# A change to a kernel

A Trainium2 kernel in Tile. Each change is traced through the code before it is run; then its result is given, and at the end why.

## The inputs

From the reference program:

~~~python
D_MODEL = 1024
BATCH = 1
SEQ = 256
DEPTH = 1
GRID_W = 64
CTX_LEN = 256
N_MIXERS = 2
N_CONV_LAYERS = (DEPTH + N_MIXERS - 1) // N_MIXERS
N_DELTA_LAYERS = DEPTH // N_MIXERS
CONV_WIDTH = 31
DN_HEADS = 8
DN_HEAD_DIM = D_MODEL // DN_HEADS
DN_SHORT_CONV = 5
DN_CHUNK = 64
N_DIRS = 2
DN_QKV = 3 * D_MODEL
DN_IN = 4 * D_MODEL + 2 * N_DIRS * DN_HEADS
FFN_HIDDEN = 4 * D_MODEL
EPS = 1e-6
DEPTH_2 = 2
BLOCK_Q = 128
MLA_HEADS = 6
MLA_Q_LORA = 384
MLA_KV_LORA = 256
MLA_NOPE = 64
MLA_ROPE = 32
MLA_V = 64
ROPE_THETA = 10000.0
DSA_HEADS = 5
DSA_DIM = 64
IDX_HEADS = 8
IDX_DIM = 64
DSA_TOPK = 256
SB_HEADS = 5
SB_DIM = 64
REL_BUCKETS = 32
REL_MAX_DIST = 128
D_FF = -(-8 * D_MODEL // (3 * 256)) * 256
PLE_DIM = 256
MIX_WIDTH = MLA_HEADS * MLA_V + DSA_HEADS * DSA_DIM + SB_HEADS * SB_DIM
D_IN = sum(IN_SPLITS)
_drawn_inputs = setup_inputs
def setup_inputs(seed=0):
    out = dict(first_inputs(seed))
    for name, value in second_inputs(seed + 1).items():
        if name != "x":
            out[name + "_2"] = value
    return out
def setup_inputs(seed=0):
    import zlib
    import numpy as np
    out = dict(_drawn_inputs(seed))
    spreads = {}
    factors = {'norm1_g': 5.307,
     'norm2_g': 3.363,
     'conv_b_pw1': 5.529,
     'conv_b_dw': 3.539,
     'conv_ln_g': 4.745,
     'conv_ln_b': 5.328,
     'conv_b_pw2': 4.036,
     'mla_q_norm_2': 7.229,
     'mla_kv_norm_2': 3.897,
     'ple_norm_2': 4.545}
    for name, (base, spread) in spreads.items():
        noise = np.random.default_rng([zlib.crc32(name.encode()), seed]).standard_normal(out[name].shape)
        drawn = base * np.exp(spread * noise) if base else spread * noise
        out[name] = __import__('jax').numpy.asarray(drawn.astype(out[name].dtype))
    for name, factor in factors.items():
        out[name] = (out[name] * factor).astype(out[name].dtype)
    return out
~~~

## The kernel

This version passes the check below. Parts that the changes do not touch are left out, as marked.

~~~python
import math
from contextlib import ExitStack
import numpy as np
import concourse.bass as bass
import concourse.tile as tile
from concourse import mybir
from concourse._compat import with_exitstack
F32 = mybir.dt.float32
F32R = mybir.dt.float32r
AF = mybir.ActivationFunctionType
ALU = mybir.AluOpType
AX = mybir.AxisListType
P = 128
T = 256
D = 1024
KB = D // P
TAPS = 31
SEG = 64
NSEG = T // SEG
PADW = SEG + TAPS - 1
NHID = 4096 // P
NFF = 2816 // P
# ... lines 23 to 29 stand in the diff
LAYERS = 2
CONV_DVE = [0, 2, 3, 5, 6]
CONV_POOL = [1, 4]
CONV_PE = [(7, TAPS), (6, 21)]
CONV_TAKEN = {k: n for k, n in CONV_PE if n < TAPS}
_QUARTERS = [(piece, c, kh) for piece in (4, 3, 2, 5) for c in range(2) for kh in range(2)]
PW1_MODS = {2 * n + 1: _QUARTERS[n] for n in range(8)}
CONV_MODS = _QUARTERS[8:14]
def _plan():
    plan = []
    def mod(piece, c, kh):
        plan.append((("mod", piece, c, kh), 2048, False))
    def mats(name, layer, n):
        for i in range(n):
            plan.append(((name, layer, i), 1024, True))
    for piece, c in ((1, 0), (0, 0), (1, 1), (0, 1)):
        for kh in range(2):
            mod(piece, c, kh)
    for i in range(16):
        plan.append((("pw1", 0, i), 1024, True))
        if i in PW1_MODS:
            mod(*PW1_MODS[i])
    for q in CONV_MODS + _QUARTERS[14:]:
        mod(*q)
    mats("pw2", 0, 8)
    for half in range(2):
        mats("w1", half, 16)
        mats("w2", half, 16)
# ... lines 58 to 69 stand in the diff
        mats("dn", l, 22)
        mats("pg", l, 8)
    return plan
def _groups(plan):
    groups, i = [], 0
    while i < len(plan):
        n = 1
        if plan[i][2] and i + 1 < len(plan) and plan[i + 1][2] and plan[i][1] + plan[i + 1][1] <= 2048:
            n = 2
        groups.append(list(range(i, i + n)))
        i += n
    return groups
PLAN = _plan()
GROUPS = _groups(PLAN)
_OFF = np.concatenate([[0], np.cumsum([384, 256, 32, 320, 64, 64, 512, 64, 8, 320, 320, 320])])
CQ, CKV, KR, DQ, DK, DV, IQ, IK, IW, SQ, SK, SV = [int(o) for o in _OFF[:-1]]
# ... lines 86 to 100 stand in the diff
def _uq_cols():
    cols = []
    for h in range(6):
        b = 96 * h
        cols += _r(b, 96) + _r(b + 80, 16) + _r(b + 64, 16)
    return cols
UQ_COLS = _uq_cols()
UK_COLS = [128 * h + i for h in range(6) for i in range(64)]
UV_COLS = [128 * h + 64 + i for h in range(6) for i in range(64)]
def _rows(w):
    k, m = w.shape
    return w.reshape(k // P, P, m).transpose(1, 0, 2)
def _tiled(w):
    k, m = w.shape
    return w.reshape(k // P, P, m // P, P).transpose(1, 2, 0, 3).reshape(P, -1)
# ... lines 116 to 121 left out
def _flat_stream(a):
    parts = {}
    def cut(name, l, arr, width):
        for i in range(arr.shape[1] // width):
            parts[(name, l, i)] = arr[:, i * width : (i + 1) * width]
# ... lines 127 to 132 left out
    pw1 = a["conv_w_pw1"][0].reshape(D, 2, KB, P)[:, ::-1].transpose(0, 2, 1, 3).reshape(D, 2 * D)
    cut("pw1", 0, _tiled(pw1), 1024)
    cut("pw2", 0, _mixed(a["conv_w_pw2"][0], PW2_EARLY, PW2_LATE), 1024)
    for half in range(2):
        w1 = a["mlp_w1"][0][:, half * 2048 : (half + 1) * 2048]
        if half == 0:
            w1 = np.concatenate([_mixed(w1[:, :D], ALL_K, []), _tiled(w1[:, D:])], axis=1)
        else:
            w1 = _tiled(w1)
        cut("w1", half, w1, 1024)
        cut("w2", half, _tiled(a["mlp_w2"][0][half * 2048 : (half + 1) * 2048]), 1024)
# ... lines 144 to 151 stand in the diff
        cut("ukv", l, both, 768)
        cut("pp", l, _tiled(a["w_ple_proj_2"][l]), 1024)
        cut("wo", l, _mixed(a["w_o_2"][l], WO_EARLY, WO_LATE), 1024)
        gu = np.stack([_tiled(a["w_gate_2"][l]).reshape(P, NFF, 1024), _tiled(a["w_up_2"][l]).reshape(P, NFF, 1024)], axis=2)
        cut("gu", l, gu.reshape(P, -1), 1024)
        cut("dn", l, _tiled(a["w_down_2"][l]), 1024)
        cut("pg", l, _tiled(a["w_ple_gate_2"][l]), 1024)
    out = []
    for g in GROUPS:
        blk = np.concatenate([parts[PLAN[i][0]] for i in g], axis=1)
        assert blk.shape == (P, sum(PLAN[i][1] for i in g))
        out.append(np.ascontiguousarray(blk).reshape(-1))
    return np.concatenate(out)
def _vec_layout():
    off, pos = {}, 0
    for name, n in (
        ("c", 8), ("b_mod", 48), ("norm1_g", 8), ("norm2_g", 8), ("final_g", 8), ("b_pw1", 16),
        ("b_dw", 8), ("ln_g", 8), ("ln_b", 8), ("b_pw2", 8), ("attn_norm", 16), ("ffn_norm", 16),
        ("ple_norm", 16), ("final_norm", 8), ("q_norm", 6), ("kv_norm", 4), ("rel", 5), ("w_dw", 8 * TAPS),
# ... lines 171 to 175 left out
def _vectors(a):
# ... lines 177 to 182 left out
    got = {
        "c": cols(a["c"]), "b_mod": cols(a["b_mod"]), "norm1_g": cols(a["norm1_g"]),
        "norm2_g": cols(a["norm2_g"]), "final_g": cols(a["final_g"]), "b_pw1": cols(a["conv_b_pw1"]),
# ... lines 186 to 188 left out
        "q_norm": cols(a["mla_q_norm_2"]), "kv_norm": cols(a["mla_kv_norm_2"]), "rel": rel, "w_dw": wdw,
# ... lines 190 to 192 left out
def _const_layout():
    off, pos = {}, 0
    for name, n in (
        ("ident", 128), ("ones", 128), ("ntri", 128), ("nones", 128), ("strict", 128), ("sneg", 128),
        ("cmask", 384), ("cs", 256), ("hot", 384),
# ... lines 198 to 202 left out
def _constants():
# ... lines 204 to 211 left out
    cmask = np.concatenate([diag, np.zeros((P, P)), diag], axis=1)
# ... lines 213 to 222 left out
    got = {
        "ident": ident, "ones": ones, "ntri": ntri, "nones": -ones, "strict": strict, "sneg": sneg,
        "cmask": cmask, "cs": cs, "hot": hot,
# ... lines 226 to 228 left out
class Weights:
    def __init__(self, nc, raw_pool, split_pool, stream, whole):
# ... lines 231 to 235 left out
        for g, idx in enumerate(GROUPS):
            self.goff.append(off)
# ... lines 238 to 242 left out
        self.raw = {}
# ... lines 244 to 247 left out
        self.at = 0
        self.paused = False
    def _raw(self, i):
        g, pos = self.group_of[i]
        if g not in self.raw:
            w = sum(PLAN[j][1] for j in GROUPS[g])
            if PLAN[i][2] or i < 8:
                t = self.raw_pool.tile([P, 2048], F32, tag="raw", name=f"raw{g}")
# ... lines 256 to 261 left out
    def load(self, upto):
        while self.next_load <= min(upto, len(PLAN) - 1):
            self.parts[self.next_load] = self._raw(self.next_load)
            self.next_load += 1
    def hi(self, upto):
        self.load(upto)
        while self.next_split <= min(upto, len(PLAN) - 1):
            i = self.next_split
            if PLAN[i][2]:
                raw = self.parts.pop(i)
                hi = self.split_pool.tile([P, 1024], F32R, tag="hi", name=f"hi{i}")
                self.nc.scalar.copy(hi[:, : PLAN[i][1]], raw)
                self.half[i] = (raw, hi)
            self.next_split += 1
    def rest(self, upto):
        for i in sorted(self.half):
            if i <= upto:
                raw, hi = self.half.pop(i)
                w = PLAN[i][1]
                lo = self.split_pool.tile([P, 1024], F32R, tag="lo", name=f"lo{i}")
                self.nc.vector.tensor_sub(lo[:, :w], raw, hi[:, :w])
                self.parts[i] = (hi, lo)
    def _look(self, i):
        n = LOOK
        while n and i + 1 < self.limit:
# ... lines 287 to 289 left out
    def ahead(self, hi=False):
        if self.paused:
            return
        if hi:
            self.hi(self._look(self.at - 1))
        self.rest(self._look(self.at - 1))
    def get(self, key):
        i = self.at
        assert PLAN[i][0] == key, (PLAN[i][0], key)
        if self.paused and PLAN[i][2]:
            assert i in self.parts
        elif PLAN[i][2]:
            self.hi(self._look(i))
            self.rest(i)
        else:
            self.load(i + (4 if PLAN[i - 1][0][0] == "mod" and i > 8 else LOOK))
        self.at += 1
        return self.parts.pop(i)
@with_exitstack
def tile_conformer_then_mixer(ctx: ExitStack, tc: tile.TileContext, stream, xT, pT, vec, con, out):
# ... lines 310 to 312 left out
    rawp = ctx.enter_context(tc.tile_pool(name="rawp", bufs=3))
    spp = ctx.enter_context(tc.tile_pool(name="spp", bufs=LOOK + 1))
    xsp = ctx.enter_context(tc.tile_pool(name="xsp", bufs=2))
    tp = ctx.enter_context(tc.tile_pool(name="tp", bufs=2))
    big = ctx.enter_context(tc.tile_pool(name="big", bufs=1))
    dram = ctx.enter_context(tc.tile_pool(name="dram", bufs=1, space=bass.MemoryType.DRAM))
    pp_ = ctx.enter_context(tc.tile_pool(name="pp_", bufs=8, space=bass.MemoryType.PSUM))
    def bank(name):
        return pp_.tile([P, 512], F32, tag="b", name=name)
# ... lines 322 to 328 left out
    def whole(g):
        n = len(wholes)
        wholes.append(g)
        if n % 5 >= 2 and n >= 8:
            return rawp.tile([P, 2048], F32, tag="raw", name=f"raw{g}")
        if (n + (n < 8)) % 2 == 0:
            return cp.tile([P, 2048], F32, tag="pp", name=f"raw{g}")
        return xsp.tile([P, 2048], F32, tag="cx", name=f"raw{g}", bufs=1)
    W = Weights(nc, rawp, spp, stream, whole)
    W.limit = [key for key, _, _ in PLAN].index(("pw2", 0, 0))
    def V(name, i=0, n=None):
        off, cnt = VEC[name]
        return vecs[:, off + i : off + i + (n if n is not None else cnt - i)]
    def C(name):
        off, cnt = CON[name]
        return cons[:, off : off + cnt]
    ident, ones = C("ident"), C("ones")
    epst = cp.tile([P, 1], F32, name="epst")
    nc.vector.memset(epst, EPS)
    bg = []
    def slot():
        for g in list(bg):
            try:
                next(g)
            except StopIteration:
                bg.remove(g)
    def drain():
        while bg:
            slot()
    def ln_exp():
        nc.scalar.preload_act_table_set("natural_log_exp_and_others")
    def rsqrt_(dst, src, scale):
        n = src.shape[0]
        nc.scalar.activation(dst, src, AF.Ln, bias=epst[:n], scale=scale)
        nc.scalar.activation(dst, dst, AF.Exp, scale=-0.5)
    def split(xs, k, src):
        nc.scalar.copy(xs[:, k, :T], src)
        nc.vector.tensor_sub(xs[:, k, T:], src, xs[:, k, :T])
    def split_scaled(xs, k, src, g):
        nc.scalar.activation(xs[:, k, :T], src, AF.Copy, scale=g)
        nc.vector.scalar_tensor_tensor(xs[:, k, T:], src, g, xs[:, k, :T], ALU.mult, ALU.subtract)
    def square_add(acc, src, first, scale=None, tag="sq"):
        if first:
            if scale is None:
                nc.scalar.activation(acc, src, AF.Square)
            else:
                nc.scalar.activation(acc, src, AF.Square, scale=scale)
            return
        s = tp.tile([P, T], F32, tag="sq", name="sq", bufs=2)
        if scale is None:
            nc.scalar.activation(s, src, AF.Square)
        else:
            nc.scalar.activation(s, src, AF.Square, scale=scale)
        nc.gpsimd.tensor_add(acc, acc, s)
    def col_sum(src):
        ps = bank("cs_ps")
        nc.tensor.matmul(ps[:, :T], ones, src, start=True, stop=True)
        return ps[:, :T]
    def sum_split(acc, last):
        ps = bank("cs_ps")
# ... lines 389 to 391 left out
    def tok_sum(src):
        ps = bank("ts_ps")
        for t in range(2):
            nc.tensor.matmul(ps[:, t : t + 1], src[:, t * P : (t + 1) * P], ones[:, 0:1], start=True, stop=True)
        return ps[:, :2]
    def mm3(ps, hi, lo, xs, k, first, last):
        nc.tensor.matmul(ps, hi, xs[:, k, :T], start=first, stop=False)
        nc.tensor.matmul(ps, lo, xs[:, k, :T], start=False, stop=False)
        nc.tensor.matmul(ps, hi, xs[:, k, T:], start=False, stop=last)
    def gemm(name, l, n_chunks, xs, nk, evac, m0=0, i0=0, per=1024, after=None):
        state = {"m": m0, "k": 0, "ps": None}
        due = []
        for i in range(n_chunks):
            hi, lo = W.get((name, l, i0 + i))
            done = []
            for b in range(per // P):
                if state["k"] == 0:
                    state["ps"] = bank("g_ps")[:, :T]
                k = state["k"]
                s = slice(b * P, (b + 1) * P)
                mm3(state["ps"], hi[:, s], lo[:, s], xs, k, k == 0, k == nk - 1)
                state["k"] += 1
                if state["k"] == nk:
                    done.append((state["m"], state["ps"]))
                    state["m"] += 1
                    state["k"] = 0
            for d in due:
                evac(*d)
            due = done
            if i == n_chunks - 1:
                for d in due:
                    evac(*d)
            W.ahead()
            slot()
            if after is not None:
                after(i)
    class Mixed:
        def __init__(self, name, l, xs, early, late, evac):
            self.name, self.l, self.xs, self.early, self.late, self.evac = name, l, xs, early, late, evac
# ... lines 431 to 434 left out
        def _mm(self, hi, lo, b, m, k, first, last):
            ps, s, xs = self.out(m), slice(b * P, (b + 1) * P), self.xs
            kw = dict(skip_group_check=True)
            nc.tensor.matmul(ps, hi[:, s], xs[:, k, :T], start=first and m < 4, stop=False, **kw)
            nc.tensor.matmul(ps, lo[:, s], xs[:, k, :T], start=False, stop=False, **kw)
            nc.tensor.matmul(ps, hi[:, s], xs[:, k, T:], start=False, stop=last, **kw)
        def step(self):
            if self.banks is None:
                self.banks = [bank("mx_ps") for _ in range(4)]
            hi, lo = W.get((self.name, self.l, self.i))
            k = self.early[self.i]
            last = self.i == len(self.early) - 1 and not self.late
            for m in range(8):
                self._mm(hi, lo, m, m, k, self.i == 0, last)
            W.ahead()
            self.i += 1
        def finish(self):
            nl, b = len(self.late), 0
            for m in range(8):
                for j, k in enumerate(self.late):
                    if b % 8 == 0:
                        hi, lo = W.get((self.name, self.l, self.i))
                        self.i += 1
                    self._mm(hi, lo, b % 8, m, k, False, j == nl - 1)
                    b += 1
                self.evac(m, self.out(m))
                if m < KB - 2:
                    W.ahead()
    cz = cp.tile([P, KB, 32], F32, name="cz")
    nc.vector.memset(cz, 0.0)
    nc.scalar.activation(cz[:, :, 0], V("c"), AF.Silu)
# ... lines 466 to 504 left out
    xs = xsp.tile([P, KB, 512], F32R, tag="xs", name="xs_h1")
    diag_b = xsp.tile([P, KB, 512], F32, tag="xs", name="diag_b").rearrange("p k (j c) -> p (k j) c", c=P)
# ... lines 507 to 580 left out
        while k in CONV_TAKEN and k not in part_of:
# ... lines 582 to 591 left out
    def convs_pool():
        for k in CONV_POOL:
            while k not in glu:
                yield
            even, odd = cb[:, k, :], tp.tile([P, T], F32, tag="odd", name="odd", bufs=1)
            sums, moved = (even, odd), shift[0] is not None
            for j in range(TAPS):
                src = upad[:, k, :, j : j + SEG]
                if j == 0:
                    nc.scalar.activation(seg(even), src, AF.Identity, bias=V("b_dw", k, 1), scale=tap(k, j))
                elif j == 1 and not moved:
                    nc.scalar.activation(seg(odd), src, AF.Copy, scale=tap(k, j))
                else:
                    t = tp.tile([P, T], F32, tag="t384", name="product", bufs=6)
                    nc.scalar.activation(seg(t), src, AF.Copy, scale=tap(k, j))
                    if j == 1:
                        nc.gpsimd.tensor_tensor(odd, t, shift[0], ALU.subtract)
                    else:
                        nc.gpsimd.tensor_tensor(sums[j % 2], sums[j % 2], t, ALU.add)
                if j % 3 == 2:
                    yield
            nc.gpsimd.tensor_tensor(even, even, odd, ALU.add)
            bg.append(ln_sums(k, None if moved else nc.gpsimd))
            yield
    def conv_pe(k, n):
        ps = bank("conv_ps")[:, :T]
        for j in range(n):
            nc.tensor.matmul(ps, diag(k, j), upad[:, k, :, j : j + SEG], start=(j == 0), stop=(j == n - 1))
            if j % 4 == 3:
                yield
        if n < TAPS:
            part_of[k] = ps
        else:
            yield
            yield
            nc.vector.scalar_tensor_tensor(cb[:, k, :], ps, V("b_dw", k, 1), shift[0], ALU.add, ALU.subtract)
            bg.append(ln_sums(k, None))
    stat = bank("ln_ps")
    def ln_sums(k, eng):
        if eng is not None:
            while shift[0] is None and k != CONV_DVE[0]:
                yield
            if shift[0] is None:
                yield
                ps = col_sum(cb[:, k, :])
                yield
                shift[0] = tp.tile([P, T], F32, tag="mu", name="shift", bufs=1)
                nc.scalar.activation(shift[0], ps, AF.Copy, scale=1.0 / P)
            yield
            eng.tensor_tensor(cb[:, k, :], cb[:, k, :], shift[0], ALU.subtract)
            yield
        s = tp.tile([P, T], F32, tag="sq", name="sq", bufs=2)
        nc.scalar.activation(s, cb[:, k, :], AF.Square)
        yield
# ... lines 646 to 650 left out
    def ev_pw1(m, ps):
        k, gate = m // 2, m % 2 == 0
        if gate:
            sg = tp.tile([P, T], F32, tag="t256", name="sg", bufs=6)
            nc.scalar.activation(sg, ps, AF.Sigmoid, bias=V("b_pw1", KB + k, 1))
            sgs[k] = sg
        else:
            nc.vector.scalar_tensor_tensor(
                upad[:, k, :, TAPS // 2 : TAPS // 2 + SEG], seg(ps), V("b_pw1", k, 1), seg(sgs[k]), ALU.add, ALU.mult
            )
            glu.add(k)
# ... lines 662 to 664 left out
    bg.append(convs_dve())
    bg.append(convs_pool())
    gemm("pw1", 0, 16, xs, KB, ev_pw1, after=after_pw1)
# ... lines 668 to 673 left out
    for k, n in CONV_PE:
        for _ in conv_pe(k, n):
            slot()
# ... lines 677 to 680 left out
    W.limit = len(PLAN)
    first = W.at + 2
    W.hi(first + 1)
    W.load(first + 3)
    nc.sync.dma_start(cons[:, 256:], con[:, 256:])
    drain()
    W.rest(first)
# ... lines 688 to 690 left out
    nc.vector.tensor_scalar(mu, stat[:, :T], 1.0 / D, None, ALU.mult)
    m2 = tp.tile([P, T], F32, tag="t256", name="m2", bufs=6)
    nc.scalar.activation(m2, stat[:, :T], AF.Square, scale=1.0 / D)
    nc.vector.scalar_tensor_tensor(m2, stat[:, T:], 1.0 / D, m2, ALU.mult, ALU.subtract)
    rstd = tp.tile([P, T], F32, tag="rbc", name="rstd")
    rsqrt_(rstd, m2, 1.0)
    W.rest(first + 1)
    mod_add(2, 0, 24)
    nc.vector.scalar_tensor_tensor(G2, mods[:, 4, :], 1.0, V("norm2_g"), ALU.add, ALU.mult)
    nc.vector.tensor_mul(gb, mods[:, 2, :], V("b_pw2"))
    for k in range(KB):
        nc.gpsimd.tensor_scalar(h[:, k, :], h[:, k, :], gb[:, k : k + 1], None, ALU.add)
    nc.scalar.preload_act_table_set("silu_and_others")
    xs = xsp.tile([P, KB, 512], F32R, tag="xs", name="xs_ln")
# ... lines 705 to 707 left out
    def ev_pw2(m, ps):
        nc.vector.scalar_tensor_tensor(h[:, m, :], ps, mods[:, 2, m : m + 1], h[:, m, :], ALU.mult, ALU.add)
# ... lines 710 to 714 left out
        if m < KB - 2:
            nc.scalar.activation(hg[:, m, :], h[:, m, :], AF.Copy, scale=G2[:, m : m + 1])
        else:
            nc.vector.tensor_scalar_mul(hg[:, m, :], h[:, m, :], G2[:, m : m + 1])
    pw2 = Mixed("pw2", 0, xs, PW2_EARLY, PW2_LATE, ev_pw2)
# ... lines 720 to 724 left out
    def ln_act(k):
        t = normed[k] = tp.tile([P, T], F32, tag="t256", name="lnx", bufs=6)
        nc.scalar.activation(t, cb[:, k, :], AF.Silu, scale=V("ln_g", k, 1), bias=V("ln_b", k, 1))
# ... lines 728 to 730 left out
    for k in range(KB + 2):
# ... lines 732 to 737 left out
        if 0 < k <= KB:
            split(xs, k - 1, normed[k - 1])
        if k == 1:
            W.hi(first + 2)
            W.rest(first + 2)
        if k > 1:
            slot()
        W.paused = True
        if k - 2 in PW2_EARLY:
            pw2.step()
        W.paused = False
        if k in (4, 6):
            W.hi(W.at + k // 2 - 2)
            W.rest(W.at + k // 2 - 2)
# ... lines 752 to 755 left out
    rsqrt_(rbc, sum_split(accA, sq_last[0]), 1.0 / D)
    xs = xsp.tile([P, KB, 512], F32R, tag="xs", name="xs_h2")
# ... lines 758 to 760 left out
    def bias_tiles():
        for hh in range(5):
            relb = tp.tile([32, P], F32, tag="relb", name="relb", bufs=1)
            nc.vector.tensor_copy(relb, V("rel", hh, 1)[:32].to_broadcast([32, P]))
            yield
            ps = bank("rel_ps")
            nc.tensor.matmul(ps[:, :384], relb, C("hot")[:32], start=True, stop=True)
            yield
            rs = tp.tile([P, 384], F32, tag="t384", name="relrow", bufs=6)
            nc.scalar.copy(rs, ps[:, :384])
            nc.gpsimd.dma_start(skew[hh, :P], rs)
            flat = skew[hh].rearrange("p c -> (p c)")
            for c0, base, n in ((0, 255, 128), (128, 127, 256)):
                src = flat[base : base + P * 383].rearrange("(p c) -> p c", c=383)[:, :n]
                nc.gpsimd.dma_start(biasr[:, hh, c0 : c0 + n], src)
            yield
    squares = {}
    def w1_square(m, ps):
        a = squares[m] = tp.tile([P, T], F32, tag="t256", name="actv", bufs=6)
# ... lines 780 to 786 left out
    xh2 = xs
    mod_add(5, 0, 8)
    w1a = Mixed("w1", 0, xh2, ALL_K, [], None)
    first = W.at
    W.rest(first + 1)
# ... lines 792 to 794 left out
    W.paused = True
    for k in range(KB + 1):
# ... lines 797 to 800 left out
        if k > 0:
            nc.vector.scalar_tensor_tensor(
                xh2[:, k - 1, T:], hg[:, k - 1, :], mods[:, 3, k - 1 : k], xh2[:, k - 1, :T], ALU.add, ALU.subtract
# ... lines 804 to 808 left out
        if k > 1:
            W.hi(first + k)
            W.rest(first + k)
    W.paused = False
    W.ahead(hi=True)
    order = [0, 4, 1, 5, 2, 6, 3, 7]
    w1_square(0, w1a.out(0))
    for i, m in enumerate(order):
# ... lines 817 to 819 left out
    gemm("w1", 0, 8, xh2, KB, ev_w1, m0=8, i0=8, after=lambda i: bg.append(bias_tiles()) if i == 2 else None)
    def ev_w2a(m, ps):
        nc.vector.scalar_tensor_tensor(h[:, m, :], ps, mods[:, 5, m : m + 1], h[:, m, :], ALU.mult, ALU.add)
    gemm("w2", 0, 16, act, 16, ev_w2a)
    bigt = big.tile([P, BIG], F32R, tag="big", name="big2")
    act = act_of["act"] = bigt[:, : 16 * 512].rearrange("p (k t) -> p k t", k=16)
    gemm("w1", 1, 16, xh2, KB, ev_w1)
# ... lines 827 to 829 left out
    nc.vector.tensor_mul(fa, V("final_g"), V("attn_norm", 0, KB))
    xs = xsp.tile([P, KB, 512], F32R, tag="xs", name="xs_l0")
    def ev_w2(m, ps):
        nc.vector.scalar_tensor_tensor(h[:, m, :], ps, mods[:, 5, m : m + 1], h[:, m, :], ALU.mult, ALU.add)
        split_scaled(xs, m, h[:, m, :], fa[:, m : m + 1])
        square_add(accA, h[:, m, :], m == 0)
        square_add(accB, h[:, m, :], m == 0, scale=V("final_g", m, 1))
    gemm("w2", 1, 16, act, 16, ev_w2)
    def layer(l, xs, accA, accB):
# ... lines 839 to 843 left out
        def carve(n):
            s = slice(pos[0], pos[0] + n)
# ... lines 846 to 850 left out
        proj = carve(14 * T).rearrange("p (m t) -> p m t", m=14)
        cx = xsp.tile([P, 5, 512], F32R, tag="cx", name="cx", bufs=1)
        qT = carve(6 * T).rearrange("p (m t) -> p m t", m=6)
        kT = carve(6 * T).rearrange("p (m t) -> p m t", m=6)
        mv = carve(2 * 384).rearrange("p (t c) -> p t c", t=2)
        bn = carve(5 * 384).rearrange("p (m t) -> p m t", m=5)
        isc = carve(384)
        wk = carve(384)
        mix = xsp.tile([P, KB, 512], F32R, tag="xs", name=f"mix{l}")
        rr = tp.tile([P, T], F32, tag="rbc", name="rr")
        rt = tp.tile([P, 2], F32, tag="rt", name="rt")
        r1 = None if accB is None else tp.tile([P, T], F32, tag="r1", name="r1", bufs=1)
        def token_scales():
            ln_exp()
            if accB is None:
                sums = col_sum(accA), tok_sum(accA)
                yield
                rsqrt_(rr, sums[0], 1.0 / D)
                rsqrt_(rt, sums[1], 1.0 / D)
# ... lines 870 to 872 left out
            for dst, one, fn in ((rr, r1, col_sum), (rt, r1t, tok_sum)):
                t = tp.tile(list(dst.shape), F32, tag="rtmp%d" % dst.shape[1], name="rtmp", bufs=1)
                todo.append((dst, one, t, fn(accA), fn(accB)))
            yield
            for dst, one, t, sA, sB in todo:
                rsqrt_(one, sA, 1.0 / D)
            yield
            for dst, one, t, sA, sB in todo:
                nc.vector.tensor_tensor(t, sB, one, ALU.mult)
                nc.vector.tensor_tensor(t, t, one, ALU.mult)
                rsqrt_(dst, t, 1.0 / D)
                nc.vector.tensor_tensor(dst, dst, one, ALU.mult)
        vps = []
        for t in range(2):
            vps.append(bank("v_ps"))
        for i in range(4):
            hi, lo = W.get(("v", l, i))
            for j in range(2):
                k = 2 * i + j
                s = slice(j * VW, (j + 1) * VW)
                for t in range(2):
                    xh = xs[:, k, t * P : (t + 1) * P]
                    xl = xs[:, k, T + t * P : T + (t + 1) * P]
                    nc.tensor.matmul(vps[t][:, :VW], xh, hi[:, s], start=(k == 0), stop=False)
                    nc.tensor.matmul(vps[t][:, :VW], xh, lo[:, s], start=False, stop=False)
                    nc.tensor.matmul(vps[t][:, :VW], xl, hi[:, s], start=False, stop=(k == KB - 1))
            W.ahead()
            if i == 0:
                bg.append(token_scales())
            slot()
        while bg:
            slot()
        for t in range(2):
            nc.scalar.activation(v[:, t, :], vps[t][:, :384], AF.Copy, scale=rt[:, t : t + 1])
            nc.vector.tensor_scalar(
                iw[:, t, :], vps[t][:, 384:VW], rt[:, t : t + 1], 8.0 ** -0.5, ALU.mult, ALU.mult
            )
# ... lines 910 to 919 stand in the diff
                split_scaled(cx, m, t, g)
                if m < 3:
# ... lines 922 to 964 stand in the diff
                nc.scalar.activation(rl, ps[:, :384], AF.Relu, scale=0.125)
                for t, s in ((0, slice(0, 128)), (1, slice(128, 384))):
                    w = iw[:, t, hh : hh + 1]
                    if hh == 0:
                        nc.vector.tensor_scalar_mul(isc[:, s], rl[:, s], w)
                    else:
                        nc.vector.scalar_tensor_tensor(isc[:, s], rl[:, s], w, isc[:, s], ALU.mult, ALU.add)
            yield
            cm = C("cmask")
            nc.vector.tensor_add(isc, isc, cm)
            m8 = tp.tile([P, 2, 8], F32, tag="m8", name="m8", bufs=1)
            for it in range(8):
                for t, s in ((0, slice(0, 128)), (1, slice(128, 384))):
# ... lines 978 to 991 stand in the diff
                o_ps[0] = bank("o_ps")[:, :T]
            o = o_ps[0]
            nc.tensor.matmul(o[b : b + 64, 0:256], vt(0), pT_[:, 0:256], start=True, stop=True)
            nc.tensor.matmul(o[b : b + 64, 128:256], vt(1), pT_[:, 256:384], start=False, stop=True, skip_group_check=True)
            if g % 2 == 1:
                split(mix, g // 2, o)
                mixed.add(g // 2)
        o_ps = [None]
        def soft_head(g, qh, kh, mask, scale, vt):
            ps = bank("s_ps")
            nc.tensor.matmul(ps[:, 0:128], qh[:, 0:128], kh[:, 0:128], start=True, stop=True)
# ... lines 1003 to 1005 left out
            for t, s in ((0, slice(0, 128)), (1, slice(128, 384))):
                nc.vector.tensor_tensor_reduce(
                    pr[:, s], ps[:, s], mask[:, s], 1.0, -3.0e38, ALU.add, ALU.max, mx[:, t : t + 1]
                )
            nc.vector.tensor_scalar_mul(mx[:, 2:4], mx[:, 0:2], -scale)
            for t, s in ((0, slice(0, 128)), (1, slice(128, 384))):
                nc.scalar.activation(
                    pr[:, s], pr[:, s], AF.Exp, bias=mx[:, 2 + t : 3 + t], scale=scale, accum_out=mx[:, 4 + t : 5 + t]
                )
            nc.vector.reciprocal(mx[:, 6:8], mx[:, 4:6])
# ... lines 1016 to 1021 stand in the diff
            pts = tp.tile([P, 384], F32, tag="t384", name="pts", bufs=6)
            nc.scalar.copy(pts, pt[:, :384])
            yield
            value_out(g, vt, pts)
        def stick_head(g, qh, kh, vt):
            ps = bank("z_ps")
            nc.tensor.matmul(ps[:, 0:256], kh[:, 0:128], qh, start=True, stop=True)
            nc.tensor.matmul(ps[:, 256:384], kh[:, 128:256], qh[:, 128:256], start=False, stop=True, skip_group_check=True)
            sp = tp.tile([P, 384], F32, tag="t384", name="sp", bufs=6)
            z = ps[:, :384]
            nc.scalar.activation(sp, z, AF.Abs)
            nc.scalar.activation(sp, sp, AF.Exp, scale=-1.0)
            nc.scalar.activation(sp, sp, AF.Ln, bias=1.0)
            nc.vector.scalar_tensor_tensor(sp, z, 0.0, sp, ALU.max, ALU.add)
            nc.vector.tensor_mul(sp[:, 0:128], sp[:, 0:128], C("strict"))
            nc.vector.tensor_mul(sp[:, 256:384], sp[:, 256:384], C("strict"))
            yield
            kw = dict(start=False, stop=True, skip_group_check=True)
            nc.tensor.matmul(ps[:, 0:256], C("ntri"), sp[:, 0:256], **kw)
            nc.tensor.matmul(ps[:, 128:256], C("nones"), sp[:, 256:384], **kw)
            nc.tensor.matmul(ps[:, 256:384], C("ntri"), sp[:, 256:384], **kw)
            w = tp.tile([P, 384], F32, tag="t384", name="sw", bufs=6)
            nc.vector.tensor_add(ps[:, 0:128], ps[:, 0:128], C("sneg"))
            nc.vector.tensor_add(ps[:, 256:384], ps[:, 256:384], C("sneg"))
# ... lines 1046 to 1052 stand in the diff
                for g in list(live):
                    try:
                        next(g)
                    except StopIteration:
                        live.remove(g)
                if queue:
                    g = queue.pop(0)()
# ... lines 1060 to 1068 stand in the diff
                11 + hh, proj[b : b + 64, a, :], proj[b : b + 64, c, :], lambda kt: v[:, kt, 64 * hh : 64 * hh + 64]
# ... lines 1070 to 1076 stand in the diff
            a, b = dq_at[hh]
            return lambda: soft_head(
# ... lines 1079 to 1110 stand in the diff
        for t in range(2):
            ps = bank("uv_ps")[:, :384]
            for k in range(2):
                s = slice(k * 384, (k + 1) * 384)
                xh = cx[:, 3 + k, t * P : (t + 1) * P]
                xl = cx[:, 3 + k, T + t * P : T + (t + 1) * P]
# ... lines 1117 to 1142 stand in the diff
        def ev_o(m, ps):
            nc.vector.tensor_add(h[:, m, :], ps, h[:, m, :])
            split_scaled(xf, m, h[:, m, :], V("ffn_norm", KB * l + m, 1))
            square_add(accF, h[:, m, :], m == 0)
        wo = Mixed("wo", l, mix, WO_EARLY, WO_LATE, ev_o)
        for k in WO_EARLY:
            while k not in mixed:
                slot()
            wo.step()
            slot()
        drain()
# ... lines 1154 to 1157 left out
        rsqrt_(rf, col_sum(accF), 1.0 / D)
        sgf = {}
        def ev_gu(m, ps):
            k = m // 2
            if m % 2 == 0:
                sg = tp.tile([P, T], F32, tag="t256", name="sgf", bufs=6)
# ... lines 1164 to 1166 left out
            else:
                t = tp.tile([P, T], F32, tag="t256", name="upv", bufs=6)
# ... lines 1169 to 1171 left out
        gemm("gu", l, 44, xf, KB, ev_gu)
        accP = tp.tile([P, T], F32, tag="accA", name="accP")
        xg = xsp.tile([P, KB, 512], F32R, tag="xs", name=f"xg{l}")
        def ev_dn(m, ps):
            nc.vector.tensor_add(h[:, m, :], ps, h[:, m, :])
            split_scaled(xg, m, h[:, m, :], V("ple_norm", KB * l + m, 1))
            square_add(accP, h[:, m, :], m == 0)
        gemm("dn", l, 22, act, NFF, ev_dn)
        ln_exp()
        rp = tp.tile([P, T], F32, tag="rbc", name="rp")
        rsqrt_(rp, col_sum(accP), 1.0 / D)
        accN = tp.tile([P, T], F32, tag="accB", name="accN")
        xnext = None if last else xsp.tile([P, KB, 512], F32R, tag="xs", name=f"xn{l}")
        def ev_pg(m, ps):
            t = tp.tile([P, T], F32, tag="t256", name="plg", bufs=6)
# ... lines 1187 to 1190 left out
            if not last:
                split_scaled(xnext, m, h[:, m, :], V("attn_norm", KB * (l + 1) + m, 1))
            square_add(accN, h[:, m, :], m == 0)
        gemm("pg", l, 8, xg, KB, ev_pg)
        return xnext, accN, None
    state = (xs, accA, accB)
# ... lines 1197 to 1200 left out
    rsqrt_(rn, col_sum(state[1]), 1.0 / D)
    for k in range(KB):
        nc.vector.scalar_tensor_tensor(h[:, k, :], h[:, k, :], V("final_norm", k, 1), rn, ALU.mult, ALU.mult)
# ... lines 1204 to 1224 left out
~~~

## The check

Each version is built for the chip and then run in the instruction-level simulator with its race detector on. The run must end, and the outputs must be finite and agree with the reference within bounds. A version can fail by a data race, a semaphore race, a deadlock, NaN or inf, wrong values, a read of memory that it has not written, or a refusal by the build. The simulator fills memory that was never written with NaN and refuses most reads of bytes that still belong to an earlier tile. Tile gives a tile its slot at its first write; tiles of one tag take their slots in the order in which the code first writes them, while other ready work may be reordered; a deadlock over slots is found when the kernel is built.

## Change 1, to the kernel above

~~~diff
--- before.py
+++ after.py
@@ -23,7 +23,7 @@
 BIG = NFF * 512
 ALL_K = list(range(KB))
 PW2_EARLY, PW2_LATE = [0, 1, 2, 3], [4, 5, 6, 7]
-WO_EARLY, WO_LATE = [0, 1, 2, 6, 7], [3, 4, 5]
+WO_EARLY, WO_LATE = [6, 7, 3, 4, 5], [0, 1, 2]
 EPS = 1e-6
 NEG = -1.0e30
 VW = 392
@@ -58,12 +58,10 @@
     for l in range(LAYERS):
         for i in range(4):
             plan.append((("v", l, i), 2 * VW, True))
-        mats("in", l, 11)
-        for i in range(3):
-            plan.append((("uq", l, i), 768, True))
-        plan.append((("ukv", l, 0), 768, True))
-        plan.append((("ukv", l, 1), 768, True))
-        mats("in2", l, 8)
+        mats("in", l, 19)
+        for name, n in (("ukv", 2), ("uq", 3)):
+            for i in range(n):
+                plan.append(((name, l, i), 768, True))
         mats("pp", l, 2)
         mats("wo", l, 8)
         mats("gu", l, 44)
@@ -86,15 +84,15 @@
 def _r(start, n):
     return list(range(start, start + n))
 def _in_tiles():
-    t = [_r(CQ + 128 * j, 128) for j in range(3)]
+    t = [_r(IK, 64) * 2]
+    t += [_r(IQ + 128 * j, 128) for j in range(4)]
+    t += [_r(SQ, 128), _r(SK, 128), _r(SQ + 128, 128), _r(SK + 128, 128)]
+    t.append(_r(KR, 32) + _r(KR + 16, 16) + _r(KR, 16) + _r(SK + 256, 64))
+    t.append(_r(DQ + 256, 64) + _r(SQ + 256, 64))
+    t.append(_r(DK, 64) * 2)
+    t += [_r(DQ, 128), _r(DQ + 128, 128)]
+    t += [_r(CQ + 128 * j, 128) for j in range(3)]
     t += [_r(CKV + 128 * j, 128) for j in range(2)]
-    t.append(_r(KR, 32) + _r(KR + 16, 16) + _r(KR, 16) + _r(SK + 256, 64))
-    t += [_r(IQ + 128 * j, 128) for j in range(4)]
-    t.append(_r(IK, 64) * 2)
-    t += [_r(SQ, 128), _r(SK, 128), _r(SQ + 128, 128), _r(SK + 128, 128)]
-    t.append(_r(DK, 64) * 2)
-    t.append(_r(DQ + 256, 64) + _r(SQ + 256, 64))
-    t += [_r(DQ, 128), _r(DQ + 128, 128)]
     return t
 IN_TILES = _in_tiles()
 V_COLS = _r(SV, 320) + _r(DV, 64) + _r(IW, 8)
@@ -144,8 +142,7 @@
     for l in range(LAYERS):
         win = a["w_in_2"][l]
         cut("v", l, _rows(win[:, V_COLS]).reshape(P, -1), 2 * VW)
-        cut("in", l, _tiled(win[:, sum(IN_TILES[:11], [])]), 1024)
-        cut("in2", l, _tiled(win[:, sum(IN_TILES[11:], [])]), 1024)
+        cut("in", l, _tiled(win[:, sum(IN_TILES, [])]), 1024)
         cut("uq", l, _tiled(a["mla_w_uq_2"][l][:, UQ_COLS]), 768)
         ukv = a["mla_w_ukv_2"][l]
         both = np.concatenate([_tiled(ukv[:, UK_COLS]), _rows(ukv[:, UV_COLS]).reshape(P, -1)], axis=1)
@@ -910,10 +907,21 @@
         cacc = tp.tile([P, T], F32, tag="cacc", name="cacc", bufs=1)
         kacc = tp.tile([P, T], F32, tag="kacc", name="kacc", bufs=1)
         CS = C("cs")
-        ready, mixed = set(), set()
-        slots = {5: 5, 6: 0, 7: 1, 8: 2, 9: 3, 10: 4, 11: 7, 12: 8, 13: 9, 14: 10, 15: 11, 16: 6, 17: 12, 18: 13}
+        mixed = set()
+        have = set()
+        def rope_keys(d):
+            t1 = tp.tile([P, T], F32, tag="rope1", name="rope1", bufs=1)
+            t2 = tp.tile([P, T], F32, tag="rope2", name="rope2", bufs=1)
+            nc.vector.tensor_mul(t1[0:32], d[0:32], CS[0:32])
+            nc.vector.tensor_mul(t2[0:32], d[32:64], CS[32:64])
+            for b in (64, 96):
+                nc.vector.tensor_add(kT[b : b + 32, 0, :], t1[0:32], t2[0:32])
+            yield
+            nc.scalar.copy(kT[64:128, 1:6, :], kT[64:128, 0:1, :].to_broadcast([64, 5, T]))
         def ev_in(m, ps):
-            if m < 5:
+            have.add(m)
+            if m >= 14:
+                m -= 14
                 t = tp.tile([P, T], F32, tag="t256", name="cfull", bufs=6)
                 nc.vector.tensor_mul(t, ps, rr)
                 g = V("q_norm", 3 * l + m, 1) if m < 3 else V("kv_norm", 2 * l + m - 3, 1)
@@ -922,43 +930,40 @@
                     square_add(cacc, t, m == 0)
                 else:
                     square_add(kacc, t, m == 3)
-                if m == 4:
-                    bg.append(c_norms())
                 return
-            d = proj[:, slots[m], :]
-            if m in (11, 13, 16, 17, 18):
+            d = proj[:, m, :]
+            if m in (5, 7, 10, 12, 13):
                 nc.vector.scalar_tensor_tensor(d, ps, 0.125, rr, ALU.mult, ALU.mult)
             else:
                 nc.vector.tensor_mul(d, ps, rr)
-            if m == 5:
-                t1 = tp.tile([P, T], F32, tag="rope1", name="rope1", bufs=1)
-                t2 = tp.tile([P, T], F32, tag="rope2", name="rope2", bufs=1)
-                nc.vector.tensor_mul(t1[0:32], d[0:32], CS[0:32])
-                nc.vector.tensor_mul(t2[0:32], d[32:64], CS[32:64])
-                for hh in range(6):
-                    nc.gpsimd.tensor_tensor(kT[64:96, hh, :], t1[0:32], t2[0:32], ALU.add)
+            if m == 9:
+                bg.append(rope_keys(d))
+            if m == 6:
+                queue.append(sb_head(1))
+            if m == 8:
+                queue.extend(sb_head(hh) for hh in (2, 3))
             if m == 10:
-                bg.append(indexer())
-            if m == 14:
-                queue.extend(sb_head(hh) for hh in (1, 2, 3))
-            if m == 16:
                 queue.append(sb_head(4))
         rq = tp.tile([P, T], F32, tag="rq", name="rq", bufs=1)
         rk = tp.tile([P, T], F32, tag="rk", name="rk", bufs=1)
         rkt = tp.tile([P, 2], F32, tag="rkt", name="rkt", bufs=1)
         def c_norms():
-            rsqrt_(rq, col_sum(cacc), 1.0 / 384)
-            rsqrt_(rk, col_sum(kacc), 1.0 / 256)
-            rsqrt_(rkt, tok_sum(kacc), 1.0 / 256)
-            yield
+            sums = col_sum(kacc), tok_sum(kacc), col_sum(cacc)
+            yield
+            rsqrt_(rk, sums[0], 1.0 / 256)
+            rsqrt_(rkt, sums[1], 1.0 / 256)
+            rsqrt_(rq, sums[2], 1.0 / 384)
+            nc.vector.tensor_mul(rq[64:128], rq[64:128], CS[64:128])
         def indexer():
             for hh in range(8):
                 if hh % 2 == 0:
                     yield
+                while 1 + hh // 2 not in have:
+                    yield
                 b = 64 * (hh % 2)
                 ps = bank("ix_ps")
-                q = proj[b : b + 64, hh // 2, :]
-                kk = proj[b : b + 64, 4, :]
+                q = proj[b : b + 64, 1 + hh // 2, :]
+                kk = proj[b : b + 64, 0, :]
                 nc.tensor.matmul(ps[:, 0:128], q[:, 0:128], kk[:, 0:128], start=True, stop=True)
                 nc.tensor.matmul(ps[:, 128:384], q[:, 128:256], kk, start=True, stop=True)
                 rl = tp.tile([P, 384], F32, tag="t384", name="rl", bufs=6)
@@ -978,14 +983,16 @@
                     src = isc if it == 0 else wk
                     nc.vector.max(m8[:, t, :], src[:, s])
                     nc.vector.match_replace(wk[:, s], m8[:, t, :], src[:, s], -3.0e38)
-                if it % 2 == 1:
-                    yield
+                yield
             nc.vector.tensor_tensor(wk, wk, isc, ALU.is_equal)
             nc.vector.scalar_tensor_tensor(wk, wk, NEG, cm, ALU.mult, ALU.add)
             for hh in range(5):
                 nc.gpsimd.tensor_tensor(bn[:, hh, :], biasr[:, hh, :], wk, ALU.add)
-            ready.add("bn")
-            yield
+            yield
+            while 13 not in have:
+                yield
+            queue.extend(dsa_head(hh) for hh in range(5))
+            queue.append(sb_head(0))
         def value_out(g, vt, pT_):
             b = 64 * (g % 2)
             if g % 2 == 0:
@@ -1016,6 +1023,7 @@
             for t, s in ((0, slice(0, 128)), (1, slice(128, 384))):
                 nc.vector.tensor_scalar_mul(pr[:, s], pr[:, s], mx[:, 6 + t : 7 + t])
             yield
+            yield
             pt = bank("pt_ps")
             for j in range(3):
                 nc.tensor.transpose(pt[:, j * P : (j + 1) * P], pr[:, j * P : (j + 1) * P], ident)
@@ -1046,7 +1054,7 @@
             nc.scalar.activation(w, ps[:, :384], AF.Exp)
             yield
             value_out(g, vt, w)
-        queue = []
+        queue, uk, uv = [], [], []
         def heads():
             live = []
             while len(mixed) < KB:
@@ -1060,9 +1068,9 @@
                     next(g)
                     live.append(g)
                 yield
-        sq_at = {0: (7, 0), 1: (7, 64), 2: (9, 0), 3: (9, 64), 4: (6, 64)}
-        sk_at = {0: (8, 0), 1: (8, 64), 2: (10, 0), 3: (10, 64), 4: (5, 64)}
-        dq_at = {0: (12, 0), 1: (12, 64), 2: (13, 0), 3: (13, 64), 4: (6, 0)}
+        sq_at = {0: (5, 0), 1: (5, 64), 2: (7, 0), 3: (7, 64), 4: (10, 64)}
+        sk_at = {0: (6, 0), 1: (6, 64), 2: (8, 0), 3: (8, 64), 4: (9, 64)}
+        dq_at = {0: (12, 0), 1: (12, 64), 2: (13, 0), 3: (13, 64), 4: (10, 0)}
         def sb_head(hh):
             (a, b), (c, _) = sq_at[hh], sk_at[hh]
             return lambda: stick_head(
@@ -1070,7 +1078,7 @@
             )
         def mla_head(hh):
             return lambda: soft_head(
-                hh, qT[0:96, hh, :], kT[0:96, hh, :], C("cmask"), 96.0 ** -0.5,
+                hh, qT[:, hh, :], kT[:, hh, :], C("cmask"), 96.0 ** -0.5,
                 lambda kt: mv[:, kt, 64 * hh : 64 * hh + 64],
             )
         def dsa_head(hh):
@@ -1079,32 +1087,24 @@
                 6 + hh, proj[b : b + 64, a, :], proj[b : b + 64, 11, :], bn[:, hh, :], 1.0,
                 lambda kt: v[:, kt, 320:384],
             )
-        gemm("in", l, 11, xs, KB, ev_in)
-        for i in range(3):
-            hi, lo = W.get(("uq", l, i))
-            for j in range(2):
-                hh = 2 * i + j
-                ps = bank("uq_ps")[:, :T]
-                for k in range(3):
-                    s = slice((3 * j + k) * P, (3 * j + k + 1) * P)
-                    mm3(ps, hi[:, s], lo[:, s], cx, k, k == 0, k == 2)
-                nc.vector.tensor_mul(qT[0:64, hh, :], ps[0:64], rq[0:64])
-                t1 = tp.tile([P, T], F32, tag="t256", name="qr1", bufs=6)
-                t2 = tp.tile([P, T], F32, tag="t256", name="qr2", bufs=6)
-                nc.vector.tensor_mul(t1[64:96], ps[64:96], CS[64:96])
-                nc.vector.tensor_mul(t2[64:96], ps[96:128], CS[96:128])
-                nc.gpsimd.tensor_tensor(t1[64:96], t1[64:96], t2[64:96], ALU.add)
-                nc.gpsimd.tensor_tensor(qT[64:96, hh, :], t1[64:96], rq[64:96], ALU.mult)
-            W.ahead()
-            slot()
+        def residual():
+            for k in range(KB):
+                nc.vector.scalar_tensor_tensor(h[:, k, :], h[:, k, :], V("final_g", k, 1), r1, ALU.mult, ALU.mult)
+                if k % 2:
+                    yield
+        if r1 is not None:
+            bg.append(residual())
+        bg.append(indexer())
+        bg.append(heads())
+        gemm("in", l, 19, xs, KB, ev_in)
+        bg.append(c_norms())
         hi, lo = W.get(("ukv", l, 0))
         for j in range(3):
             ps = bank("uk_ps")[:, :T]
             for k in range(2):
                 s = slice((2 * j + k) * P, (2 * j + k + 1) * P)
                 mm3(ps, hi[:, s], lo[:, s], cx[:, 3:5], k, k == 0, k == 1)
-            nc.vector.tensor_mul(kT[0:64, 2 * j, :], ps[0:64], rk[0:64])
-            nc.vector.tensor_mul(kT[0:64, 2 * j + 1, :], ps[64:128], rk[64:128])
+            uk.append(ps)
         W.ahead()
         slot()
         hi, lo = W.get(("ukv", l, 1))
@@ -1117,26 +1117,38 @@
                 nc.tensor.matmul(ps, xh, hi[:, s], start=(k == 0), stop=False)
                 nc.tensor.matmul(ps, xh, lo[:, s], start=False, stop=False)
                 nc.tensor.matmul(ps, xl, hi[:, s], start=False, stop=(k == 1))
-            nc.scalar.activation(mv[:, t, :], ps, AF.Copy, scale=rkt[:, t : t + 1])
+            uv.append(ps)
         W.ahead()
         slot()
-        queue.extend(mla_head(hh) for hh in range(6))
-        bg.append(heads())
-        gemm("in2", l, 8, xs, KB, ev_in, m0=11)
-        while "bn" not in ready:
-            slot()
-        queue.extend(dsa_head(hh) for hh in range(5))
-        queue.append(sb_head(0))
+        for j, ps in enumerate(uk):
+            nc.vector.tensor_mul(kT[0:64, 2 * j, :], ps[0:64], rk[0:64])
+            nc.vector.tensor_mul(kT[0:64, 2 * j + 1, :], ps[64:128], rk[64:128])
+        for t, ps in enumerate(uv):
+            nc.scalar.activation(mv[:, t, :], ps, AF.Copy, scale=rkt[:, t : t + 1])
+        due = []
+        for i in range(4):
+            done = []
+            if i < 3:
+                hi, lo = W.get(("uq", l, i))
+                for j in range(2):
+                    ps = bank("uq_ps")[:, :T]
+                    for k in range(3):
+                        s = slice((3 * j + k) * P, (3 * j + k + 1) * P)
+                        mm3(ps, hi[:, s], lo[:, s], cx, k, k == 0, k == 2)
+                    done.append((2 * i + j, ps))
+            for hh, ps in due:
+                nc.vector.tensor_mul(qT[:, hh, :], ps, rq)
+                queue.append(mla_head(hh))
+            due = done
+            if i < 3:
+                W.ahead()
+                slot()
         px = xsp.tile([P, 5, 512], F32R, tag="cx", name="px", bufs=1)
         for k in range(2):
             split(px, k, pTs[:, k, :])
         pp = cp.tile([P, KB, T], F32, tag="pp", name="pp")
         def ev_pp(m, ps):
             nc.scalar.copy(pp[:, m, :], ps)
-        if r1 is not None:
-            for k in range(KB):
-                nc.gpsimd.tensor_tensor(h[:, k, :], h[:, k, :], r1, ALU.mult)
-                nc.gpsimd.tensor_scalar(h[:, k, :], h[:, k, :], V("final_g", k, 1), None, ALU.mult)
         gemm("pp", l, 2, px, 2, ev_pp)
         accF = tp.tile([P, T], F32, tag="accA", name="accF")
         xf = xsp.tile([P, KB, 512], F32R, tag="xs", name=f"xf{l}")
~~~

### Trace

1. The diff, hunk by hunk.
   - `WO_EARLY, WO_LATE` become `[6, 7, 3, 4, 5], [0, 1, 2]`.
   - `_plan` merges `in` and `in2` into 19 chunks, and puts `ukv` before `uq`.
   - `_in_tiles` is reordered, and the host stream cuts one `in`.
   - `ev_in` indexes `proj` by `m`, shifts the latents to `m >= 14` and fills `have`. `rope_keys` is a new generator that writes `kT[64:128]`.
   - `c_norms` takes three PSUM banks before a yield and folds `CS` into `rq`.
   - `indexer` polls `have`, yields on each top-k pass and queues the DSA heads.
   - `soft_head` gets one more yield.
   - `sq_at`, `sk_at` and `dq_at` are renumbered; MLA heads contract 128 rows.
   - `residual`, `indexer` and `heads` are in `bg` before the gemm. The `ukv` banks are held in `uk` and `uv`; `uq` is evacuated one chunk late.

2. Plan against consumption. The order of `get` is v 0..3, `gemm("in", l, 19, ...)`, ukv 0, ukv 1, uq 0..2, pp, wo, and the plan gives the same. `_groups` pairs in 18 with ukv 0 (1792), ukv 1 with uq 0 (1536) and uq 1 with uq 2 (1536); none exceeds 2048. `cut("in", ...)` gives 19 pieces of 8·128 = 1024. The `assert PLAN[i][0] == key` holds.

3. Tile indices. The list counts 0 = IK twice, 1–4 = IQ, 5 = SQ, 6 = SK, 7 = SQ+128, 8 = SK+128, 9 = KR with SK+256, 10 = DQ+256 with SQ+256, 11 = DK twice, 12–13 = DQ, 14–16 = CQ, 17–18 = CKV. The 0.125 set `(5, 7, 10, 12, 13)` is exactly the SQ and DQ tiles. `proj` has 14 rows and `m` reaches 13. `sk_at[4] = (9, 64)` and `dq_at[4] = (10, 0)` match. For `m = 18`, `m -= 14` gives 4, the last `cx` row, and `square_add(kacc, t, m == 3)` starts at tile 17. All agree.

4. Is the rope still right? `rope_keys` forms `t1 + t2` from rows 0–31 and 32–63, as the removed lines did, and writes it to rows 64–95 and 96–127 of head 0; the scalar copy spreads rows 64–127 to heads 1–5. For queries, `rq[64:128]` is multiplied by `CS[64:128]`, so rows 64–95 hold q·cos·rq and rows 96–127 hold swapped q·sin·rq. The 128-row dot product is (q·cos + qswap·sin)·krot plus the 64 nope rows, as before. Each two-input vector op reads SBUF inputs from equal start quadrants, which is what the Trainium skill's VectorE page asks. `kT[0:64]` comes from `uk`, so all 128 rows are written before `mla_head` is queued.

5. Generator timing. Evacuation lags one chunk, so tile m is in `have` before slot m+1. `indexer`: slot 0 yields, slot 1 waits for tile 1, slot 2 does heads 0–1, slot 5 does 6–7, slots 6–13 do the eight passes, slot 14 makes `bn`, and slot 15 finds 13 in `have` and queues DSA 0–4 and sb 0. `sb_head(1)` starts at slot 7, 2 at 9, 3 at 10, 4 at 11; each reads tiles already evacuated.

6. Does `o_ps[0]` keep its pairing? A stick head calls `value_out` on its third `next`, a soft head now on its fourth. sb 1–4 (g 12–15) deliver at slots 9, 11, 12, 13. DSA 0–4 (g 6–10) start at 15–19 and deliver at 18–22. sb 0 (g 11) starts at 20 and delivers at 22, the same slot as g 10. `live` runs g 10 first because it was appended first, so the even head allocates and the odd one completes. MLA 0 is queued at uq chunk 1 and starts at slot 22 at the earliest, after that pair has been served; g 0..5 follow in order. Pairing survives by list order.

7. `c_norms` against its readers. It is appended after the gemm, past the last evacuation; its first `next` is at slot 19 (after ukv 0) and its second at slot 20 (after ukv 1). The loops over `uk` and `uv` come after slot 20, so `rk`, `rkt` and `rq` are written in code order before their first reads.

8. Do eight PSUM banks suffice? At slot 19, `uk` holds 3 and `c_norms` takes 3; the o bank of g 6/7 is finished by `split` in the same slot. `uv` takes 2, which makes 8. In slot 20, `heads` precedes `c_norms` in `bg`, and g 8 delivers: `bank("o_ps")` is a ninth request, written in the code before any of the eight is read out. Is this a cycle?

9. The release of the three sums needs only `rsqrt_(rk, sums[0], ...)`, `rsqrt_(rkt, ...)` and `rsqrt_(rq, ...)`. Those read finished matmuls and write tiles unconnected to g 8. First writes of tag `b` stay in order, but these ScalarE readers are other ready work and may go ahead, so three banks come free. The o bank, dsa 3's `pt` and sb 0's `z_ps` then proceed, and the `uk` and `uv` readers follow from `rk` and `rkt`. No reader of the eight depends on the ninth tile, so this is a stall, not a cycle. It is the tightest place.

10. Other slots. `t384` has 6; with four soft heads in flight at most about five of `pr` and `pts` live together, and `mx` finishes before the first yield. Tag `xs` has two slots: the layer's `xs` and `mix`, with `xf` first written after the gemm has finished with `xs`. `cx` has one, and `px` follows the last `uq` matmul.

11. `wo`. Pairs complete in the order 6, 7, 3, 4, 5, 0, 1, 2, which is `WO_EARLY` and then `WO_LATE`. Five early chunks plus 24/8 = 3 late ones make 8, and the host `_mixed` uses the same lists. `drain()` runs before `finish`, so late rows 0–2 are written. `Mixed` holds 4 banks beside heads whose s and pt banks are transient; room remains.

12. `residual` multiplies `h` by `final_g` and `r1` in one VectorE op, the same product as the removed pair. It ends within five slots, `r1` is complete after the earlier `while bg`, and `h` is next read in `ev_o`.

13. Weighing: no wrong index, unwritten read or broken pairing was found, and Tile orders the moved accesses. The riskiest new access is the ninth PSUM bank at slot 20, closed by the `rsqrt_` reads of `sums`, which depend on nothing behind it; a residual chance of a build deadlock stays there. The forecast is a pass.

Verdict before the run: it passes the check (chance of passing: 81 in 100).

### Result

The version deadlocked.

~~~text
DeadlockException: Deadlock detected!
Tile o_ps_5026 (needed by I-5027, InstMatmult from kernel.py::1001) is waiting for a slot of tag 'b' of pool 'pp_' (bufs=8); all of that tag's slots are held by cs_ps_4999, cs_ps_5004, ts_ps_5001, uk_ps_4953, uk_ps_4960, uk_ps_4967, uv_ps_5010, uv_ps_5017.
Tile raw84_5317 (needed by I-5318, InstDMACopy from kernel.py::256) is waiting for a slot of tag 'raw' of pool 'rawp' (bufs=3); all of that tag's slots are held by raw81_5006, raw82_5101, raw83_5196.
If the tiles on a line above must be live at the same time, raise bufs= for their tag or give some of them another tag.
  line 1232, in kernel: with tile.TileContext(nc) as tc:
~~~

## Trying a fix

Step 8 counts the eight banks: three `uk_ps`, three sums (`cs_ps_4999`, `ts_ps_5001`, `cs_ps_5004`) and two `uv_ps`; `o_ps_5026` is the ninth. The `raw84_5317` line names three raw slots, not banks. In slot 20 `heads` runs before `c_norms` resumes, so the g 8 matmul and the g 9 `nc.scalar.copy(pts, pt[:, :384])` precede the three `rsqrt_` reads in the code. The sums are still held, so those reads did not go ahead as step 9 expected; likely ScalarE stays behind that copy. The fault was set off by the `yield` between `sums` and its reads. A repair can read the sums out before `heads` runs again. Moving that `yield` does so and keeps the late `uk` and `uv` evacuation.

~~~diff
--- before.py
+++ after.py
@@ -950,9 +950,9 @@
         def c_norms():
             sums = col_sum(kacc), tok_sum(kacc), col_sum(cacc)
-            yield
             rsqrt_(rk, sums[0], 1.0 / 256)
             rsqrt_(rkt, sums[1], 1.0 / 256)
             rsqrt_(rq, sums[2], 1.0 / 384)
             nc.vector.tensor_mul(rq[64:128], rq[64:128], CS[64:128])
+            yield
         def indexer():
             for hh in range(8):
~~~

The sums are now read in slot 19, before any later bank request, so they no longer stand behind g 8. In slot 20 three `uk_ps` and two `uv_ps` stay held, and the o bank of g 8, the `pt_ps` of g 9 and the `z_ps` of sb 0 bring the count to exactly eight. The slots after the `uq` chunks need fewer. The count has no spare bank, and a fault in the later heads or in `wo` may have been hidden; both risks look modest. Chance of passing: 85 in 100.

The patched version passed the check.

The pass confirms that reading the three sums in slot 19 clears the deadlock; it does not single out the `pts` copy as the link, which the try called likely. The placing of g 8 and g 9 in slot 20 also takes it that the left-out lines 1003 to 1005 of `soft_head` hold no `yield`. The patch cures the fault for the check, and was not run on a chip. It gives up the pause that let other work be written between the sums' matmuls and their reads; the late `uk` and `uv` readout stays.

## Why change 1 failed

A tag's tiles that must be live together have to fit its `bufs`. When they already fill it, some read that frees one must be able to run without waiting for the next first write. The first half comes from the message's own advice. The second is inferred from the order of the code, and the patch, which changes only that order, bears it out.

Before the change these lines were protected. `c_norms` read each sum in the same step that asked for its bank, and the `uk` and `uv` banks were evacuated inside their loops. The heads also joined `bg` only after both `ukv` chunks, so no o bank was asked for while those chunks were in hand.

On a chip. The build stops while the instructions are being ordered, so no program exists and nothing reaches a chip.

The trace in hindsight. Step 8 was right, including the count and the order "`heads` precedes `c_norms` in `bg`". Step 9 went wrong: "these ScalarE readers are other ready work and may go ahead, so three banks come free". That work may be reordered was taken as a promise that it will be.

"No reader of the eight depends on the ninth tile" looked at data only. Listing that slot's ScalarE instructions in code order would have shown the `rsqrt_` calls standing behind a copy that needs a bank asked for after the ninth. Step 13 named this place as the riskiest and closed it on step 9 alone. The patched version passed once the reads stood before the next run of `heads`.

To carry over. When a change holds PSUM banks across a `slot()` or a `yield` before their reads are written, count the banks held at each first write of that tag. If the pool is full, show that a reader that frees one can run without that write. Placing it before the write in the code, as the patch does, is a sound way; do not count on reordering alone.
